# A change to a kernel

A Trainium2 kernel in Tile for eight cores. Each change is traced through the code before it is run; then its result is given, and at the end why.

## The inputs

From the reference program:

~~~python
D_MODEL = 1024
BATCH = 1
SEQ = 256
DEPTH = 1
D_MIX = D_MODEL
ATTN_HEADS = 8
HEAD_DIM = 64
D_ATTN = ATTN_HEADS * HEAD_DIM
CONV_GROUPS = 8
D_CONV = D_MIX - D_ATTN
CONV_WIDTH = 3
IDX_HEADS = 8
IDX_DIM = 64
MAX_TOPK = 256
Q_BLOCK = 128
PEER_HEADS = 8
PEER_KEYS = 128
PEER_EXPERTS = PEER_KEYS * PEER_KEYS
PEER_HALF = 128
PEER_QDIM = 2 * PEER_HALF
PEER_TOPK = 16
EPS = 1e-6
SPLITS = [D_ATTN, D_ATTN, D_ATTN, D_CONV, D_CONV, D_CONV, IDX_HEADS * IDX_DIM, IDX_DIM, IDX_HEADS]
D_IN = sum(SPLITS)
kernel_name = "hybrid_dsa_shortconv_peer_block"
_drawn_inputs = setup_float32
def setup_float32(seed: int = 0) -> dict:
    key = jax.random.key(0)
    ks = jax.random.split(key, 20)
    f32 = jnp.float32
    nrm = lambda k, shape, s: jax.random.normal(k, shape, f32) * s
    return {
        "x": nrm(ks[0], (BATCH, SEQ, D_MODEL), 1.0),
        "c": nrm(ks[1], (BATCH, D_MODEL), 1.0),
        "norm1_w": 1.0 + nrm(ks[2], (D_MODEL,), 0.02),
        "norm2_w": 1.0 + nrm(ks[3], (D_MODEL,), 0.02),
        "w_ada": nrm(ks[4], (D_MODEL, 6 * D_MODEL), D_MODEL ** -0.5),
        "b_ada": nrm(ks[5], (6 * D_MODEL,), 0.02),
        "w_in": nrm(ks[6], (D_MODEL, D_IN), D_MODEL ** -0.5),
        "q_norm_w": 1.0 + nrm(ks[7], (HEAD_DIM,), 0.02),
        "k_norm_w": 1.0 + nrm(ks[8], (HEAD_DIM,), 0.02),
        "conv_w": nrm(ks[9], (CONV_WIDTH, D_CONV), CONV_WIDTH ** -0.5),
        "conv_b": nrm(ks[10], (D_CONV,), 0.01),
        "attn_out_norm_w": 1.0 + nrm(ks[11], (D_ATTN,), 0.02),
        "conv_out_norm_w": 1.0 + nrm(ks[12], (D_CONV,), 0.02),
        "w_out": nrm(ks[13], (D_MIX, D_MODEL), D_MIX ** -0.5),
        "peer_wq": nrm(ks[14], (D_MODEL, PEER_HEADS * PEER_QDIM), D_MODEL ** -0.5),
        "peer_subkeys": nrm(ks[15], (PEER_HEADS, 2, PEER_KEYS, PEER_HALF), PEER_HALF ** -0.5),
        "peer_u": nrm(ks[16], (PEER_EXPERTS, D_MODEL), D_MODEL ** -0.5),
        "peer_v": nrm(ks[17], (PEER_EXPERTS, D_MODEL), PEER_HEADS ** -0.5),
    }
def setup_float32(seed=0):
    import zlib
    import numpy as np
    out = dict(_drawn_inputs(seed))
    spreads = {}
    factors = {'norm2_w': 10.736,
     'q_norm_w': 8.0,
     'k_norm_w': 8.0,
     'conv_b': 8.0,
     'attn_out_norm_w': 12.183,
     'conv_out_norm_w': 13.36}
    for name, (base, spread) in spreads.items():
        noise = np.random.default_rng([zlib.crc32(name.encode()), seed]).standard_normal(out[name].shape)
        drawn = base * np.exp(spread * noise) if base else spread * noise
        out[name] = __import__('jax').numpy.asarray(drawn.astype(out[name].dtype))
    for name, factor in factors.items():
        out[name] = (out[name] * factor).astype(out[name].dtype)
    return out
def setup_inputs():
    return {k: jnp.asarray(v).astype(jnp.bfloat16) for k, v in setup_float32(0).items()}
~~~

## The kernel

This version passes the check below. Parts that the changes do not touch are left out, as marked.

~~~python
import numpy as np
import concourse.bass as bass
from concourse import mybir
ALL = ("core_a", "core_b", "hbm")
BF = mybir.dt.bfloat16
F32 = mybir.dt.float32
OP = mybir.AluOpType
AF = mybir.ActivationFunctionType
AX = mybir.AxisListType
ET = mybir.EngineType
GROUPS = [list(range(8))]
EPS = 1e-6
NEG = -1e30
def input_shard_spec():
    return {
        "c": (None, ALL),
        "w_ada": (ALL, None),
        "conv_w": (None, ALL),
        "conv_b": (ALL,),
        "peer_subkeys": (ALL, None, None, None),
        "peer_u": (ALL, None),
        "peer_v": (ALL, None),
    }
def kernel(tc, ins, outs):
    with tc.manual_schedule(engines={ET.PE, ET.Activation, ET.DVE, ET.SP}):
        body(tc, ins, outs)
def body(tc, ins, outs):
    nc = tc.nc
    V, S, P, PE, SY = nc.vector, nc.scalar, nc.gpsimd, nc.tensor, nc.sync
    def bc(ap, axis, n):
        a = ap.unsqueeze(axis)
        shp = list(a.shape)
        shp[axis] = n
        return a.to_broadcast(shp)
    def gate(inst, dep):
        tc.add_manual_dep(
            inst.ins,
            dep.ins.name,
            mybir.DependencyInfo(mybir.DependencyClass.Sync, mybir.DependencyReason.DATA),
            reason="pace the loads",
        )
    def dperm(ap, k):
        return ap.rearrange("p (m k) -> p k m", k=8)[:, k]
    def exchange(stream, outs_, moves, shared_ins=()):
        with tc.collective(
            replica_groups=GROUPS, shared_outs=outs_, shared_ins=list(shared_ins), sems=1, stream=stream
        ) as cc:
            (recv,) = cc.sems
            total = 0
            start = len(nc.cur_bb.bb.instructions)
            for o, i, kw in moves:
                total += cc.remote_dma_broadcast_einops(o, i, remote_sem=recv, **kw)
            triggers = [i for i in nc.cur_bb.bb.instructions[start:] if isinstance(i, mybir.InstRemoteDMABroadcastHostgenTriggerAnt)]
            extra = dict(acquire_for_writing=list(shared_ins)) if shared_ins else {}
            cc.wait_inc(recv, total, acquire=outs_, **extra)
        return triggers[-1]
    with (
        tc.sbuf_pool(name="sb", bufs=1) as sb,
        tc.sbuf_pool(name="ur", bufs=4) as urp,
        tc.psum_pool(name="psm", bufs=4) as psm,
        tc.psum_pool(name="pst", bufs=2) as pst,
        tc.psum_pool(name="psv", bufs=2) as psv,
    ):
        pools = [sb]
        def t(shape, dt, name, tag=None):
            kw = {"tag": tag} if tag else {}
            return pools[-1].tile(shape, dt, name=name, **kw)
        early = tc.sbuf_pool(name="early", bufs=1)
        ep = early.__enter__()
        def te(shape, dt, name):
            return ep.tile(shape, dt, name=name)
        def mm_ps(name):
            return psm.tile([128, 512], F32, name=name, tag="mm")
        def ac_ps(name):
            return psv.tile([128, 512], F32, name=name, tag="acc")
        def tp_ps(name):
            return pst.tile([128, 1024], BF, name=name, tag="tp")
        c_sb = t([128, 1], BF, "c_sb")
        SY.dma_start(out=c_sb[:], in_=ins["c"][0, :].rearrange("(p o) -> p o", o=1))
        x_sb = te([128, 2, 1024], BF, "x_sb")
        for n in range(2):
            SY.dma_start(out=x_sb[:, n, :], in_=ins["x"][0][128 * n : 128 * n + 128, :])
        wada = te([128, 6144], BF, "wada")
        SY.dma_start(out=wada[:, 0:2048], in_=ins["w_ada"][:, 0:2048])
        vec = t([56, 128], BF, "vec")
        SY.dma_start(out=vec[0:48, :], in_=ins["b_ada"][:].rearrange("(k p) -> k p", p=128))
        SY.dma_start(out=vec[48:56, :], in_=ins["norm1_w"][:].rearrange("(k p) -> k p", p=128))
        pid = SY.partition_id()
        win = ins["w_in"]
        wt = te([128, 8, 520], BF, "wt")
        IQ, IK, Q, K, CC, CB, CX, VV, IW = 0, 64, 128, 192, 256, 320, 384, 448, 512
        def dyn_cols(dst, base, n):
            return SY.dma_start(
                out=wt[:, :, dst : dst + n],
                in_=win[:, bass.ds(pid * n + base, n)].rearrange("(k p) c -> p k c", p=128),
            )
        dyn_cols(IQ, 3072, 64)
        causal = np.where(np.arange(256)[None, :] <= np.arange(256)[:, None], 0.0, NEG).astype(np.float32)
        table = np.full((8, 64, 128), NEG, np.float32)
        for r in range(8):
            table[r, 0:16] = causal[16 * r : 16 * r + 16, 0:128]
            table[r, 16:32] = causal[128 + 16 * r : 144 + 16 * r, 0:128]
            table[r, 48:64] = causal[128 + 16 * r : 144 + 16 * r, 128:256]
        causal_d = nc.inline_tensor(table.reshape(512, 128), name="causal_tab")
        cneg = t([64, 128], F32, "cneg")
        SY.dma_start(out=cneg[:], in_=causal_d[bass.ds(pid * 64, 64), :])
        SY.dma_start(out=wt[:, :, IK : IK + 64], in_=win[:, 3584:3648].rearrange("(k p) c -> p k c", p=128))
        dyn_cols(IW, 3648, 1)
        d_q = dyn_cols(Q, 0, 64)
        dyn_cols(K, 512, 64)
        dyn_cols(VV, 1024, 64)
        dyn_cols(CC, 2048, 64)
        dyn_cols(CX, 2560, 64)
        dyn_cols(CB, 1536, 64)
        wq = t([128, 8, 256], BF, "wq")
        sk = t([128, 2, 128], BF, "sk")
        SY.dma_start(out=sk[:], in_=ins["peer_subkeys"][0].rearrange("h n m -> n h m"))
        SY.dma_start(out=wada[:, 2048:3584], in_=ins["w_ada"][:, 2048:3584])
        d_wq = SY.dma_start(out=wq[:], in_=ins["peer_wq"][:, bass.ds(pid * 256, 256)].rearrange("(k p) c -> p k c", p=128))
        ve2 = t([21, 128], BF, "ve2")
        V.memset(ve2[:], 0.0)
        x_own = t([32, 1024], BF, "x_own")
        for q in range(2):
            SY.dma_start(out=x_own[16 * q : 16 * q + 16, :], in_=ins["x"][0][bass.ds(pid * 16 + 128 * q, 16), :])
        wo = sb.tile([128, 8, 1024], BF, name="wo", tag="wo")
        SY.dma_start(out=wada[:, 3584:6144], in_=ins["w_ada"][:, 3584:6144])
        SY.dma_start(out=wo[:, 4:6, :], in_=ins["w_out"][512:768, :].rearrange("(k p) d -> p k d", p=128))
        d_wo = SY.dma_start(out=wo[:, 6:8, :], in_=ins["w_out"][768:1024, :].rearrange("(k p) d -> p k d", p=128))
        for g in range(2):
            SY.dma_start(
                out=wo[:, 2 * g : 2 * g + 2, :],
                in_=ins["w_out"][256 * g : 256 * g + 256, :].rearrange("(k p) d -> p k d", p=128),
            )
        v_sb = t([128, 16, 1024], BF, "v_sb")
        u_sb = [urp.tile([128, 4, 1024], BF, name=f"u_sb{g}", tag="u") for g in range(4)]
        SY.dma_start(
            out=u_sb[0][:, 0:2], in_=ins["peer_u"][0:256, :].rearrange("(i j) d -> j i d", j=128)
        )
        def load_u(b0, n):
            return [
                SY.dma_start(
                    out=u_sb[b0 // 4][32 * q : 32 * q + 32, b0 % 4 : b0 % 4 + n].rearrange("e i (b d) -> e (i b) d", b=4),
                    in_=ins["peer_u"][128 * b0 : 128 * (b0 + n), 256 * q : 256 * q + 256].rearrange("(b e) d -> e b d", e=32),
                )
                for q in range(4)
            ][0]
        d_u = {b0: load_u(b0, n) for b0, n in ((2, 2), (4, 2), (6, 1), (7, 1), (8, 2), (10, 2), (12, 2), (14, 2))}
        d_v = [
            SY.dma_start(
                out=v_sb[:, 4 * g : 4 * g + 4, :],
                in_=ins["peer_v"][512 * g : 512 * g + 512, :].rearrange("(i j) d -> j i d", j=128),
            )
            for g in range(4)
        ]
        h2 = t([128, 8, 8, 32], BF, "h2")
        xr = t([128, 8, 32], F32, "xr")
        ltrt = t([128, 2, 16, 128], BF, "ltrt")
        lt, rt = ltrt[:, 0], ltrt[:, 1]
        S.preload_act_table_set("natural_log_exp_and_others")
        idf = t([128, 128], F32, "idf")
        P.memset(idf[:], 0.0)
        P.affine_select(
            out=idf[:], in_=idf[:], compare_op=OP.not_equal, fill=1.0, base=0, pattern=[[-1, 128]], channel_multiplier=1
        )
        qa = t([128, 1280], BF, "qa")
        qb = t([64, 1280], BF, "qb")
        V.memset(qa[:], 0.0)
        V.memset(qb[:], 0.0)
        mneg = t([64, 128], BF, "mneg")
        zer = te([128, 256], BF, "zer")
        V.memset(zer[:], 0.0)
        eps_t = t([128, 1], F32, "eps_t")
        V.memset(eps_t[:], EPS)
        onesb = t([128, 128], BF, "onesb")
        V.memset(onesb[:], 1.0 / 512)
        blk64 = t([128, 128], F32, "blk64")
        V.memset(blk64[:], 0.0)
        V.memset(blk64[0:64, 0:64], 1.0 / 64)
        V.memset(blk64[64:128, 64:128], 1.0 / 64)
        up = te([64, 258], BF, "up")
        V.memset(up[:, 0:2], 0.0)
        cnb = t([64, 128], BF, "cnb")
        sel = te([128, 320], F32, "sel")
        P.memset(sel[:], 0.0)
        mask16 = t([128, 16], F32, "mask16")
        def rsqrt(out, in_, scale):
            S.activation(out, in_, AF.Ln, bias=eps_t[0 : out.shape[0]], scale=scale)
            S.activation(out, out, AF.Exp, scale=-0.5)
        def warm(n):
            ps = ac_ps(f"warm{len(warmed)}")
            warmed.append(0)
            for _ in range(n):
                PE.matmul(ps[:, 0:256], lhsT=zer[:, 0:128], rhs=zer[:], start=True, stop=True)
        warmed = []
        V.tensor_reduce(out=mask16[:], in_=idf[:].rearrange("p (h t) -> p t h", t=16), axis=AX.X, op=OP.add)
        idb = t([128, 128], BF, "idb")
        V.tensor_copy(idb[:], idf[:])
        eighth = te([16, 32], BF, "eighth")
        V.memset(eighth[:], 0.0)
        V.tensor_scalar_mul(eighth[:].rearrange("p (b two) -> p b two", two=2)[:, :, 0], idf[0:16, 0:16], 0.125)
        th = t([128, 1], F32, "th")
        silu = t([128, 1], F32, "silu")
        shl = t([128, 2], BF, "shl")
        V.tensor_scalar(out=th[:], in0=c_sb[:], scalar1=-1.0, scalar2=80.0, op0=OP.mult, op1=OP.min)
        S.activation(th[:], th[:], AF.Exp)
        V.tensor_scalar_add(th[:], th[:], 1.0)
        V.reciprocal(th[:], th[:])
        V.tensor_mul(silu[:], th[:], c_sb[:])
        V.tensor_copy(shl[:, 0:1], silu[:])
        V.tensor_sub(shl[:, 1:2], silu[:], shl[:, 0:1])
        def mod_mm(b0, n, name):
            ps = ac_ps("modps" + name)
            if b0 == 0:
                PE.matmul(ps[:, 0:32], lhsT=vec[0:16, :], rhs=eighth[:], start=True, stop=False, skip_group_check=True)
            for b in range(n):
                PE.matmul(
                    ps[:, 2 * b : 2 * b + 2], lhsT=wada[:, (b0 + b) * 128 : (b0 + b + 1) * 128], rhs=shl[:], start=(b0 > 0), stop=True, skip_group_check=(b0 == 0)
                )
            return ps
        def mod_send(ps, n, name, stream):
            part = t([128, n], F32, "modp" + name)
            last = V.tensor_reduce(
                out=part[:], in_=ps[:, 0 : 2 * n].rearrange("p (b two) -> p b two", two=2), axis=AX.X, op=OP.add
            )
            allp = t([128, 8, n], F32, "moda" + name)
            mod_triggers.append(exchange(stream, [allp[:]], [(allp[:], part[:], dict(repeat="R p f -> S p R f"))]))
            return allp, last
        def mod_sum(allp, b0, n, name):
            res = t([128, n], F32, "mod" + name)
            V.tensor_reduce(out=res[:], in_=allp[:].rearrange("p r b -> p b r"), axis=AX.X, op=OP.add)
            if b0:
                V.tensor_add(res[:], res[:], vT[:, b0 : b0 + n])
            return res
# ... lines 234 to 238 left out
        dg = te([128, 2, 2, 128], BF, "dg")
        vps = tp_ps("vps")
        PE.transpose(vps[:, 0:56], vec[:], idb[0:56, 0:56])
        vT = t([128, 56], F32, "vT")
        m1ps = mod_mm(0, 16, "1")
        def diag_hi(n):
            S.activation(dg[:, n, 0, :], idf[:], AF.Identity, scale=rr[:, n : n + 1])
        def diag_lo(n):
            V.scalar_tensor_tensor(
                out=dg[:, n, 1, :], in0=idf[:], scalar=rr[:, n : n + 1], in1=dg[:, n, 0, :], op0=OP.mult, op1=OP.subtract
            )
# ... lines 250 to 259 left out
        diag_lo(1)
        gate(d_q, m1last)
        with tc.issue_after(mod_triggers[0]):
            P.tensor_copy(cnb[:], cneg[:])
        P.dma_start(out=ve2[0:8, :], in_=ins["norm2_w"][:].rearrange("(k p) -> k p", p=128))
        P.dma_start(out=ve2[8:12, :], in_=ins["attn_out_norm_w"][:].rearrange("(k p) -> k p", p=128))
        P.dma_start(out=ve2[12:16, :], in_=ins["conv_out_norm_w"][:].rearrange("(k p) -> k p", p=128))
        P.dma_start(out=ve2[16:19, 0:64], in_=ins["conv_w"][:, :])
        P.dma_start(out=ve2[19:20, 0:64], in_=ins["conv_b"][:].rearrange("(o p) -> o p", o=1))
        P.dma_start(out=ve2[20:21, 0:64], in_=ins["q_norm_w"][:].rearrange("(o p) -> o p", o=1))
        P.dma_start(out=ve2[20:21, 64:128], in_=ins["k_norm_w"][:].rearrange("(o p) -> o p", o=1))
        V.tensor_copy(vT[:], vps[:, 0:56])
        xps = [mm_ps(f"xps{b}") for b in range(4)]
# ... lines 273 to 287 left out
        iwp = pst.tile([128, 512], F32, name="iwp", tag="tp")
# ... lines 289 to 300 left out
        def dummy(n):
            for _ in range(n):
                PE.matmul(wps_[:, 0:256], lhsT=zer[:, 0:128], rhs=zer[:], start=True, stop=True)
        def h_low(k):
            i_ = PE.matmul(p1[:, 0:256], lhsT=wt[:, k, IQ : IQ + 128], rhs=hl[:, k, :], start=False, stop=(k == 7))
            dummy(1)
            return i_
        order = (0, 2, 4, 6, 1, 3, 5, 7)
        for j, k in enumerate(order):
            xk = xps[k // 2][:, 256 * (k % 2) : 256 * (k % 2) + 256]
            S.activation(hh[:, k, 0:256], xk, AF.Identity, scale=a1[:, k : k + 1])
            V.scalar_tensor_tensor(
                out=hl[:, k, :], in0=xk, scalar=a1[:, k : k + 1], in1=hh[:, k, 0:256], op0=OP.mult, op1=OP.subtract
# ... lines 314 to 333 left out
        hlx = te([128, 2, 2, 128], BF, "hlx")
        hi, lo = hlx[:, :, 0], hlx[:, :, 1]
        p1v = p1[:, 0:256].rearrange("p (q t) -> p q t", q=2)
        iqx = t([128, 2, 2, 8, 16], BF, "iqx")
        iwx = t([128, 2], F32, "iwx")
        def bias_of(ps, m, name):
            b_ = t([m, 1], F32, name)
            V.tensor_reduce(out=b_[:], in_=ps[0:m, 256:258], axis=AX.X, op=OP.add)
            return b_
        S.activation(hi, p1v, AF.Identity, bias=b1[:])
        lo_ = V.scalar_tensor_tensor(out=lo, in0=p1v, scalar=b1[:], in1=hi, op0=OP.add, op1=OP.subtract)
        gate(d_wq, lo_)
        iw = t([128, 3], F32, "iw")
        V.tensor_copy(iw[:], iwp[:, 0:3])
        V.tensor_scalar_add(iw[:, 0:2], iw[:, 0:2], iw[:, 2:3])
        def qv(tile_):
            return tile_.rearrange("p (q s t) -> p q s t", q=2, s=8)
        a2a = dict(rearrange="R p q S t -> S p R q t")
        exchange(
            "iq",
            [iqx[64:128]],
            [
                (iqx[64:128, q], hlx[0:64, q].rearrange("p e (s t) -> p e s t", s=8), dict(rearrange="R p e S t -> S p e R t"))
                for q in (1, 0)
            ],
        )
        exchange("iw", [iwx[:]], [(iwx[:], iw[:, 0:2], dict(rearrange="R (S p) n -> S (R p) n"))])
        def proj_pass(ps, col, m, src, start, stop, ks=range(8)):
            w = 258 if src is hh else 256
            return [
                PE.matmul(
                    ps[0:m, 0:w], lhsT=wt[:, k, col : col + m], rhs=src[:, k, :], start=(start and k == 0), stop=(stop and k == 7)
                )
                for k in ks
            ]
        v2ps = tp_ps("v2ps")
        PE.transpose(v2ps[:, 0:21], ve2[:], idb[0:21, 0:21])
        p2 = mm_ps("p2")
        proj_pass(p2, Q, 128, hh, True, False)
        proj_pass(p2, Q, 128, hl, False, True)
        scps = mm_ps("scps")
        PE.matmul(scps[0:64, 0:128], lhsT=idb[0:64, 0:64], rhs=cnb[:], start=True, stop=False)
        rl = te([128, 384], F32, "rl")
        scp = {}
        for n in (1, 0):
            w = 128 * (n + 1)
            scp[n] = mm_ps(f"scp{n}")
            for i, (a, b) in enumerate(((0, 0), (0, 1), (1, 0))):
                PE.matmul(
                    scp[n][:, 0:w].rearrange("p (q t) -> p q t", t=128),
                    lhsT=iqx[64:128, n, a].rearrange("p r t -> p (r t)"),
                    rhs=hlx[64:128, 0 : n + 1, b],
                    start=(i == 0),
                    stop=(i == 2),
                )
        V.tensor_scalar_mul(
            sel[:, 80:272].rearrange("p (a x) -> p a x", x=96)[:, :, 0:16], bc(mask16[:], 1, 2), iwx[:, 1:2]
        )
        V.tensor_scalar_mul(sel[:, 0:16], mask16[:], iwx[:, 0:1])
        vB = t([128, 21], F32, "vB")
        V.tensor_copy(vB[:], v2ps[:, 0:21])
        V.tensor_scalar_mul(vB[0:64, 20:21], vB[0:64, 20:21], 0.125)
        dw = te([64, 3, 64], BF, "dw")
        for j in range(3):
            V.tensor_scalar_mul(dw[:, j, :], idf[0:64, 0:64], vB[0:64, 16 + j : 17 + j])
        b2 = bias_of(p2, 128, "b2")
        sqq = te([128, 256], F32, "sqq")
        qkb = te([128, 256], F32, "qkb")
        S.activation(sqq[:], p2[:, 0:256], AF.Square, bias=b2[:])
        V.tensor_scalar(out=rl[:, 128:384], in0=scp[1][:, 0:256], scalar1=0.0, scalar2=None, op0=OP.max)
        S.activation(rl[:, 0:128], scp[0][:, 0:128], AF.Relu)
        S.activation(qkb[:], p2[:, 0:256], AF.Identity, bias=b2[:])
        msq = pst.tile([128, 512], F32, name="msq", tag="tp")
        PE.matmul(msq[:, 0:256], lhsT=blk64[:], rhs=sqq[:], start=True, stop=True)
        for j, i in enumerate((1, 2, 0)):
            PE.matmul(
                scps[0:64, 0:128],
                lhsT=sel[:, 64 * i : 64 * i + 64],
                rhs=rl[:, 128 * i : 128 * i + 128],
                start=False,
                stop=(j == 2),
            )
        p3 = ac_ps("p3")
        proj_pass(p3, CC, 128, hh, True, True)
        rep = t([64, 2, 4, 32], BF, "rep")
        P.memset(rep[:], 0.0)
        p4 = ac_ps("p4")
        proj_pass(p4, CX, 64, hh, True, True)
        skT = t([128, 2, 128], BF, "skT")
        wqT = [sb.tile([128, 1024], BF, name=f"wqT{h}", tag=f"lr{h}") for h in range(2)]
        skp = tp_ps("skp")
        for h in range(2):
            PE.transpose(skp[:, 128 * h : 128 * h + 128], sk[:, h, :], idb[:])
        vp = mm_ps("vp")
        for n in range(2):
            for e in range(2):
                for k in range(8):
                    PE.matmul(
                        vp[:, 64 * n : 64 * n + 64],
                        lhsT=hh[:, k, 128 * n : 128 * n + 128] if e == 0 else hh[:, k, 256:257].to_broadcast([128, 128]),
                        rhs=wt[:, k, VV : VV + 64],
                        start=(e == 0 and k == 0),
                        stop=(e == 1 and k == 7),
                    )
        xo = t([128, 8, 32], F32, "xo")
        rn = te([128, 256], F32, "rn")
        qkn = te([128, 256], F32, "qkn")
        qkh = te([128, 256], BF, "qkh")
        qkl = te([128, 256], BF, "qkl")
        v_own = te([128, 2, 64], BF, "v_own")
        cc_sb = te([64, 256], F32, "cc_sb")
        cb_sb = te([64, 256], F32, "cb_sb")
        rsqrt(rn[:], msq[:, 0:256], 1.0)
        kall = t([128, 8, 256], BF, "kall", tag="kall")
        vall = t([128, 8, 128], BF, "vall")
        ycv = t([128, 9, 32], F32, "ycv")
        gath = dict(repeat="R p f -> S p R f")
        def qd(ap):
            return ap.rearrange("p r (q t) -> p r q t", q=2)
        def spread(ap):
            return ap.rearrange("p (r x) -> p r x", x=160)[:, :, 0:32].rearrange("p r (q t) -> p r q t", q=2)
        qk_trigger = []
        def send_qk():
            qk_trigger.append(exchange(
                "qk",
                [kall[:], qa[:], qb[:]],
                [
                    (spread(qa[0:64]), qv(qkh[0:64, :]), a2a),
                    (spread(qa[64:128]), qv(qkh[0:64, :]), a2a),
                    (kall[0:64], qkh[64:128, :], gath),
                    (spread(qb[:]), qv(qkl[0:64, :]), a2a),
                    (kall[64:128], qkl[64:128, :], gath),
                ],
            ))
        cps = mm_ps("cps")
        yc = te([64, 256], F32, "yc")
        cy_sb = te([64, 256], F32, "cy_sb")
        bs = {}
        cx_sb = te([64, 256], F32, "cx_sb")
        def step_b3():
            bs[3] = bias_of(p3, 128, "b3")
            S.activation(cc_sb[:], p3[0:64, 0:256], AF.Identity, bias=bs[3][0:64])
        def step_qkn():
            V.scalar_tensor_tensor(out=qkn[:], in0=qkb[:], scalar=vB[:, 20:21], in1=rn[:], op0=OP.mult, op1=OP.mult)
            S.copy(qkh[:], qkn[:])
        def step_b4():
            b4 = bias_of(p4, 64, "b4")
            S.activation(cx_sb[:], p4[0:64, 0:256], AF.Identity, bias=b4[:])
            P.tensor_mul(up[:, 2:258], cx_sb[:], cc_sb[:])
            S.copy(skT[:], skp[:, 0:256].rearrange("p (h n) -> p h n", h=2))
            S.activation(cb_sb[:], p3[64:128, 0:256], AF.Identity, bias=bs[3][64:128])
            S.copy(v_own[:].rearrange("p n c -> p (n c)"), vp[:, 0:128])
        def step_qkl():
            V.tensor_sub(qkl[:], qkn[:], qkh[:])
            send_qk()
        def step_up():
            for j in range(3):
                PE.matmul(cps[0:64, 0:256], lhsT=dw[:, j, :], rhs=up[:, j : j + 256], start=(j == 0), stop=(j == 2))
            S.copy(wqT[0][:], wqps[0][:])
            S.activation(cy_sb[:], cps[0:64, 0:256], AF.Identity, bias=vB[0:64, 19:20])
            wq_transposes(1)
            S.copy(wqT[1][:], wqps[1][:])
        vc_trigger = []
        def step_yc():
            yc_last = P.tensor_mul(yc[:], cy_sb[:], cb_sb[:])
            vc_trigger.append(exchange(
                "vc",
                [ycv[:]],
                [
                    (qd(ycv[0:64, 1:9]), qv(yc[:]), a2a),
                    (qd(ycv[64:128, 0:8]), qv(yc[:]), a2a),
                ],
            ))
        keep_ps = mm_ps("keep")
        def keep(n):
            for _ in range(n):
                PE.matmul(keep_ps[:, 0:256], lhsT=zer[:, 0:128], rhs=zer[:], start=True, stop=True)
        def wq_transposes(h):
            wp_ = tp_ps(f"wqp{h}")
            for k in range(8):
                PE.transpose(wp_[:, 128 * k : 128 * k + 128], wq[:, k, 128 * h : 128 * h + 128], idb[:])
            wqps[h] = wp_
        wqps = {}
        wqk = t([128, 8, 256], BF, "wqk")
        wqkps = {}
        def wqk_mm(k2):
            ps = mm_ps(f"wqkp{k2}")
            for kk in range(2):
                k = 2 * k2 + kk
                for h in range(2):
                    PE.matmul(
                        ps[:, 256 * kk + 128 * h : 256 * kk + 128 * h + 128],
                        lhsT=dperm(wqT[h][:], k),
                        rhs=skT[:, h, :],
                        start=True,
                        stop=True,
                    )
            wqkps[k2] = ps
        def wqk_copy(k2):
            S.copy(wqk[:, 2 * k2 : 2 * k2 + 2, :], wqkps[k2][:].rearrange("p (k n) -> p k n", k=2))
        sc = te([64, 128], F32, "sc")
        m8 = te([64, 64], F32, "m8")
        scw = te([64, 2, 128], F32, "scw")
        cur = scps[0:64, 0:128]
        for r in range(8):
            V.max(out=m8[:, 8 * r : 8 * r + 8], in_=cur)
            if r < 7:
                nxt = scw[:, r % 2, :]
                V.match_replace(out=nxt, in_to_replace=m8[:, 8 * r : 8 * r + 8], in_values=cur, imm_value=-3e38)
                cur = nxt
            if r == 0:
                S.copy(sc[:], scps[0:64, 0:128])
                step_qkn()
            if r == 1:
                step_qkl()
                step_b3()
            if r == 2:
                step_b4()
                wq_transposes(0)
                m2ps = mod_mm(16, 32, "2")
                step_up()
            if r == 4:
                m2all, m2_last = mod_send(m2ps, 32, "2", "mod2")
                gate(d_wo, m2_last)
                with tc.issue_after(qk_trigger[0]):
                    exchange("va", [vall[:]], [(vall[:], v_own[:].rearrange("p n c -> p (n c)"), gath)])
                step_yc()
            if r == 5:
                for a in range(2):
                    rep_last = V.tensor_copy(rep[32 * a : 32 * a + 32, a], bc(idb[32 * a : 32 * a + 32, 32 * a : 32 * a + 32], 1, 4))
        mb = t([64, 64], F32, "mb")
        mc = t([64, 64], F32, "mc")
        tau = t([64, 1], F32, "tau")
        for a in range(2):
            V.tensor_copy(mb[32 * a : 32 * a + 32], m8[32 - 32 * a : 64 - 32 * a, :])
        V.scalar_tensor_tensor(out=mc[:], in0=m8[:], scalar=-1e29, in1=mb[:, ::-1], op0=OP.max, op1=OP.max)
        V.tensor_reduce(out=tau[:], in_=mc[:], axis=AX.X, op=OP.min)
        V.tensor_scalar(out=mneg[:], in0=sc[:], scalar1=tau[:], scalar2=NEG, op0=OP.is_lt, op1=OP.mult)
        lg = [ac_ps(f"lg{h}") for h in range(2)]
        for h in range(8):
            a, g = h // 4, h % 4
            w = slice(160 * h - 32 * g, 160 * h - 32 * g + 128)
            PE.matmul(lg[a][:, 0:256], lhsT=qa[:, w], rhs=kall[:, h, :], start=(g == 0), stop=False, skip_group_check=True)
        for h in range(8):
            a, g = h // 4, h % 4
            w = slice(160 * h - 32 * g, 160 * h - 32 * g + 128)
            PE.matmul(lg[a][:, 0:256], lhsT=qb[:, w], rhs=kall[0:64, h, :], start=False, stop=False, skip_group_check=True)
        def out_sums(sq, name):
            ps = mm_ps("os" + name)
            for m in range(4):
                PE.matmul(ps[:, 0:32], lhsT=onesb[:], rhs=sq[:, m, :], start=(m == 0), stop=(m == 3))
            return ps
        def out_proj(yw, k0, name, ps=None, ds=range(8)):
            ps = ps or mm_ps("op" + name)
            for d in ds:
                for m in range(4):
                    PE.matmul(
                        ps[:, 32 * d : 32 * d + 32],
                        lhsT=wo[:, k0 + m, 128 * d : 128 * d + 128],
                        rhs=yw[:, m, :],
                        start=(m == 0),
                        stop=(m == 3),
                    )
            return ps
        ycs = ycv[:, 1:9, :].rearrange("p (m two) t -> p m two t", two=2)[:, :, 0, :]
        ywc = t([128, 4, 32], BF, "ywc")
        sqc = t([128, 4, 32], BF, "sqc")
        P.tensor_tensor(out=sqc[:], in0=ycs, in1=ycs, op=OP.mult)
        early.__exit__(None, None, None)
        late = tc.sbuf_pool(name="late", bufs=1, reuse_waits="tile")
        lp = late.__enter__()
        pools.append(lp)
        uT = t([128, 4, 2048, 2], BF, "uT")
        uTf = uT[:].rearrange("p k e two -> p k (e two)").bitcast(F32)
        def u_pe(i):
            up_ = psv.tile([128, 1024], BF, name=f"ups{i}", tag="acc")
            for k in range(8):
                PE.transpose(up_[:, 128 * k : 128 * k + 128], dperm(u_sb[0][:, i, :], k), idb[:])
            for e in range(2):
                S.copy(
                    uT[:, :, 128 * i : 128 * i + 128, e],
                    up_[:].rearrange("p (k two e) -> p k two e", k=4, two=2)[:, :, e],
                )
        def u_dve(i):
            src = u_sb[i // 4][:, i % 4, :].bitcast(F32)
            return V.transpose(
                out=uTf[:, :, 128 * i : 128 * i + 128].rearrange("p k (b e) -> p b k e", b=4),
                in_=src.rearrange("p (b i k) -> p b k i", b=4, k=4),
            )
        mod2 = mod_sum(m2all, 16, 32, "2")
        g1b = bc(mod2[:, 0:8], 2, 32)
        a2 = t([128, 8], F32, "a2")
        V.scalar_tensor_tensor(out=a2[:], in0=mod2[:, 16:24], scalar=1.0, in1=vB[:, 0:8], op0=OP.add, op1=OP.mult)
        nmx = t([128, 2], F32, "nmx")
        pr = t([128, 2, 256], BF, "pr")
        zz = t([128, 2], F32, "zz")
        for h in range(2):
            for a in range(2):
                PE.matmul(
                    lg[h][:, 128 * a : 128 * a + 128],
                    lhsT=rep[:, a].rearrange("p g t -> p (g t)"),
                    rhs=mneg[:],
                    start=False,
                    stop=True,
                    skip_group_check=True,
                )
            V.tensor_reduce(out=nmx[:, h : h + 1], in_=lg[h][:, 0:256], axis=AX.X, op=OP.max, negate=True)
            S.activation(pr[:, h, :], lg[h][:, 0:256], AF.Exp, bias=nmx[:, h : h + 1], accum_out=zz[:, h : h + 1])
        V.tensor_tensor(out=ywc[:], in0=ycs, in1=bc(vB[:, 12:16], 2, 32), op=OP.mult)
        xops = tp_ps("xops")
        for d in range(8):
            PE.transpose(xops[:, 32 * d : 32 * d + 32], x_own[:, 128 * d : 128 * d + 128], idb[0:32, 0:32])
        S.copy(xo[:], xops[:, 0:256].rearrange("p (d t) -> p d t", d=8))
        osc = out_sums(sqc, "c")
        opc = out_proj(ywc, 4, "c")
        g2all = sb.tile([128, 1024], F32, name="g2all", tag="kall")
        g2ps = {}
        def g2_mm(e):
            g2ps[e] = mm_ps(f"g2p{e}")
            for d in range(4):
                for c in range(2):
                    PE.matmul(
                        g2ps[e][:, 128 * d : 128 * d + 128],
                        lhsT=g2hl[:, c, 4 * e + d : 4 * e + d + 1].to_broadcast([128, 128]),
                        rhs=idb[:],
                        start=(c == 0),
                        stop=(c == 1),
                    )
        def g2_copy(e):
            S.copy(g2all[:, 512 * e : 512 * e + 512], g2ps[e][:])
        rc = t([128, 32], F32, "rc")
        rsqrt(rc[:], osc[:, 0:32], 1.0)
        pt = t([128, 4, 128], BF, "pt")
        ptps = []
        for h in range(2):
            V.reciprocal(zz[:, h : h + 1], zz[:, h : h + 1])
            V.tensor_scalar_mul(pr[:, h, :], pr[:, h, :], zz[:, h : h + 1])
            ptp = tp_ps(f"ptp{h}")
            for s in range(2):
                PE.transpose(ptp[:, 128 * s : 128 * s + 128], pr[:, h, 128 * s : 128 * s + 128], idb[:])
            ptps.append(ptp)
        V.tensor_copy(pt[:, 0:2], ptps[0][:, 0:256].rearrange("p (a b) -> p a b", a=2))
        S.copy(pt[:, 2:4], ptps[1][:, 0:256].rearrange("p (a b) -> p a b", a=2))
        def rg_mul(r_, name):
            rg = t([128, 8, 32], F32, "rg" + name)
            V.tensor_tensor(out=rg[:], in0=g1b, in1=bc(r_[:], 1, 8), op=OP.mult)
            return rg
        def op_mul(ps, rg, name):
            s_ = t([128, 8, 32], F32, "ops" + name)
            V.tensor_tensor(out=s_[:], in0=ps[:, 0:256].rearrange("p (d t) -> p d t", d=8), in1=rg[:], op=OP.mult)
            return s_
        rgc = rg_mul(rc, "c")
        ywa = t([128, 4, 32], BF, "ywa")
        sqa = t([128, 4, 32], BF, "sqa")
        for a in range(2):
            yps = ac_ps(f"yps{a}")
            for h in range(4 * a, 4 * a + 4):
                hp = 64 * (h % 2)
                hc = 32 * (h // 2 - 2 * a)
                for s in range(2):
                    PE.matmul(
                        yps[hp : hp + 64, hc : hc + 32],
                        lhsT=vall[:, h, 64 * s : 64 * s + 64],
                        rhs=pt[:, 2 * a + s, 32 * (h % 4) : 32 * (h % 4) + 32],
                        start=(s == 0),
                        stop=(s == 1),
                        tile_position=(0, hp),
                    )
            ypv = yps[:, 0:64].rearrange("p (m t) -> p m t", m=2)
            S.activation(sqa[:, 2 * a : 2 * a + 2], ypv, AF.Square)
            V.tensor_tensor(
                out=ywa[:, 2 * a : 2 * a + 2], in0=ypv, in1=bc(vB[:, 8 + 2 * a : 10 + 2 * a], 2, 32), op=OP.mult
            )
        oc = op_mul(opc, rgc, "c")
        x1c = t([128, 8, 32], F32, "x1c")
        V.tensor_tensor(out=x1c[:], in0=xo[:], in1=oc[:], op=OP.add)
        osa = out_sums(sqa, "a")
        opa = out_proj(ywa, 0, "a")
        ra = t([128, 32], F32, "ra")
        rsqrt(ra[:], osa[:, 0:32], 1.0)
        rga = rg_mul(ra, "a")
        oa = op_mul(opa, rga, "a")
        for k2 in range(4):
            wqk_mm(k2)
        wqk_copy(0)
        xg = t([128, 8, 32], F32, "xg")
        x1 = xg[:, :, 0:32]
        V.tensor_tensor(out=x1, in0=oa[:], in1=x1c[:], op=OP.add)
        sq2 = t([128, 8, 32], BF, "sq2")
        S.activation(sq2[:], x1, AF.Square, scale=0.5**0.5)
        ps2 = mm_ps("ps2")
        for d in range(8):
            PE.matmul(ps2[:, 0:32], lhsT=onesb[:], rhs=sq2[:, d, :], start=(d == 0), stop=(d == 7))
        x1a = t([128, 8, 32], F32, "x1a", tag="x1a")
        V.tensor_tensor(out=x1a[:], in0=x1, in1=bc(a2[:], 2, 32), op=OP.mult)
        g2hl = t([128, 2, 8], BF, "g2hl")
        V.tensor_copy(g2hl[:, 0], mod2[:, 24:32])
        V.tensor_sub(g2hl[:, 1], mod2[:, 24:32], g2hl[:, 0])
        r2 = t([128, 32], F32, "r2")
        rsqrt(r2[:], ps2[:, 0:32], 1.0)
        V.tensor_tensor(out=x1a[:], in0=x1a[:], in1=bc(r2[:], 1, 8), op=OP.mult)
        h2o = t([128, 256], BF, "h2o")
        h2_last = V.tensor_tensor(
            out=h2o[:].rearrange("p (d t) -> p d t", d=8), in0=x1a[:], in1=bc(mod2[:, 8:16], 2, 32), op=OP.add
# ... lines 738 to 766 left out
        for i in range(2, 7):
            u_last = u_dve(i)
            if i == 3:
                gate(d_u[7], u_last)
        wrb = urp.tile([128, 2, 8, 256], BF, name="wrb", tag="u")
        wr = [wrb[:, q] for q in range(2)]
        tailb = urp.tile([128, 4096], BF, name="tailb", tag="u")
        miscb = urp.tile([128, 4096], BF, name="miscb", tag="u")
        wxb = urp.tile([128, 2, 2048], BF, name="wxb", tag="u")
# ... lines 776 to 781 left out
        gw = sb.tile([128, 2, 16, 256], BF, name="gw", tag="wo")
        gt = gw[:, 0]
        s_sb = []
        for q in range(2):
            s = t([128, 2, 128], F32, f"s{q}")
            S.copy(s[:], sps[q][:, 0:256].rearrange("p (h n) -> p h n", h=2))
            s_sb.append(s)
        S.copy(x1s[:], xsp[:, 0:256].rearrange("p (q d) -> p q d", q=2))
        aps = {}
        def a_mm(b):
# ... lines 792 to 803 left out
        def a_gelu(b):
            return S.activation(gt[:, 2 * b : 2 * b + 2, :], aps[b][:].rearrange("p (i t) -> p i t", i=2), AF.Gelu_apprx_tanh)
        rt_ = [{}, {}]
        def one_hot(q, r, h):
            d, s = rt_[q], s_sb[q]
            dst = d["rsrc"][:, r, :] if h == 0 else d["lsrc"][:, 4 + r, :]
            P.tensor_scalar(
                out=dst,
                in0=s[:, h, :],
                scalar1=d["st"][:, h, r : r + 1],
                scalar2=d["e8"][:, h, r : r + 1],
                op0=OP.is_equal,
                op1=OP.mult,
            )
        def route_front(q):
# ... lines 819 to 832 left out
            for h in range(2):
                S.activation(e8[:, h, :], st[:, h, 0:4], AF.Exp, bias=nst[:, h : h + 1])
            for h in range(2):
                S.activation(ed[:, h, :], s[:, h, :], AF.Exp, bias=nst[:, h : h + 1])
            for r in range(4):
                for h in range(2):
# ... lines 839 to 860 left out
            zs = d["zs"] = t([128, 1], F32, f"zs{q}")
            S.activation(ez[:], v16[:], AF.Exp, bias=nst[:, 2:3], accum_out=zs[:])
            tn = t([128, 1], F32, f"tn{q}")
            yield
# ... lines 865 to 890 left out
        def w_mm(q, b, eng):
            sl = slice(64 * q, 64 * q + 64)
            if b == 0:
                wxs[q] = wxb[:, q].rearrange("p (s i e) -> p s i e", s=8, i=16)
            wps = mm_ps(f"wps{q}_{b}")
            for e in range(4):
                PE.matmul(
                    wps[:, 128 * e : 128 * e + 128], lhsT=lt[sl, 4 * b + e, :], rhs=rt[sl, 4 * b + e, :], start=True, stop=True
                )
            src = wps[:].rearrange("j (e s i) -> j s i e", e=4, s=8)
            dst = wxs[q][:, :, :, 4 * b : 4 * b + 4]
            return V.tensor_copy(dst, src) if eng is V else S.copy(dst, src)
        def w_send(q):
            return exchange(
                f"wx{q}",
                [wr[q]],
                [(wr[q], wxs[q].rearrange("j s i e -> j s (i e)"), dict(rearrange="R j S f -> S j R f"))],
            )
# ... lines 909 to 916 left out
        last0 = route_tail(0)
        gate(d_v[1], last0)
        for b in range(4):
            a_mm(b)
# ... lines 921 to 929 left out
        for b in range(6, 8):
            a_mm(b)
            a_gelu(b - 1)
            if b == 6:
                with tc.issue_after(wx_trigger):
                    last1 = route_tail(1)
                gate(d_v[2], last1)
        a_gelu(7)
        accs = {}
        def gate_mul(q):
            wg = gw[:, 1, :, 128 * q : 128 * q + 128]
            wrv = wr[q].rearrange("j r (i e) -> j i r e", i=16)
            gtv = gt[:, :, 128 * q : 128 * q + 128].rearrange("j i (r e) -> j i r e", r=8)
            wgv = wg.rearrange("j i (h r e) -> j h i r e", h=2, r=4)
            for b in range(4):
                isl = slice(4 * b, 4 * b + 4)
                for h in range(2):
                    V.tensor_tensor(out=wgv[:, h, isl], in0=wrv[:, isl, h::2], in1=gtv[:, isl, h::2], op=OP.mult)
        def v_mm(q, half, i0=0, i1=16):
            wg = gw[:, 1, :, 128 * q : 128 * q + 128]
            if i0 == 0:
                accs[q, half] = mm_ps(f"acc{q}_{half}") if q else ac_ps(f"acc{q}_{half}")
            acc = accs[q, half]
            for i in range(i0, i1):
                rhs = v_sb[:, i, :].rearrange("p (s h f) -> p h s f", s=8, h=2)[:, half]
                PE.matmul(acc[:].rearrange("p (s f) -> p s f", s=8), lhsT=wg[:, i, :], rhs=rhs, start=(i == 0), stop=(i == 15))
        outf = [tailb[:, 1024 * q : 1024 * q + 1024].rearrange("p (r h d) -> p r h d", r=8, h=2) for q in range(2)]
        g2v = g2all[:].rearrange("p (s h f) -> p h s f", s=8, h=2)
        def part_of(q, half):
            poff = 512 * (2 * q + half)
            return miscb[:, poff : poff + 512].rearrange("p (s f) -> p s f", s=8)
        def send_part(q, half):
            part = part_of(q, half)
            off = 2048 + 512 * (2 * q + half)
            prs = tailb[:, off : off + 512].rearrange("p (r d) -> p r d", r=8)
            exchange(f"out{q}{half}", [prs], [(prs, part, dict(rearrange="R p S f -> S p R f"))])
            return prs
        def v_out(q, half):
            acc = accs[q, half][:].rearrange("p (s f) -> p s f", s=8)
            V.tensor_tensor(out=part_of(q, half), in0=acc, in1=g2v[:, half], op=OP.mult)
            return send_part(q, half)
        def v_last(q, half):
            wg = gw[:, 1, :, 128 * q : 128 * q + 128]
            part = part_of(q, half)
            for c, n in enumerate((6, 2)):
                cs = slice(6 * c, 6 * c + n)
                acc = ac_ps("accl0") if c == 0 else mm_ps("accl1")
                av = acc[:, 0 : 64 * n].rearrange("p (s f) -> p s f", s=n)
                for i in range(16):
                    rhs = v_sb[:, i, :].rearrange("p (s h f) -> p h s f", s=8, h=2)[:, half, cs]
                    PE.matmul(av, lhsT=wg[:, i, :], rhs=rhs, start=(i == 0), stop=(i == 15))
                V.tensor_tensor(out=part[:, cs], in0=av, in1=g2v[:, half, cs], op=OP.mult)
            return send_part(q, half)
        def v_fin(q, half, prs, on_pe):
            dsl = slice(64 * half, 64 * half + 64)
            finb = t([128, 64], BF, f"finb{q}{half}")
            if on_pe:
                ps = mm_ps("fsum")
                PE.matmul(ps[:, 0:64], lhsT=idb[:], rhs=x1h[:], start=True, stop=False)
                PE.matmul(ps[:, 0:64], lhsT=idb[:], rhs=x1l[:], start=False, stop=False)
                for r in range(8):
                    PE.matmul(ps[:, 0:64], lhsT=idb[:], rhs=prs[:, r, :], start=False, stop=(r == 7))
                V.tensor_copy(finb[:], ps[:, 0:64])
            else:
# ... lines 994 to 997 left out
        def store(q):
            SY.dma_start(
                out=outs[0][0].rearrange("(h g a) d -> g h a d", h=2, g=2)[q],
                in_=outf[q].rearrange("p r h d -> p (r h d)"),
            )
# ... lines 1003 to 1029 left out
~~~

## The check

Each version is built for the chip and then run in the instruction-level simulator with its race detector on. The run must end, and the outputs must be finite and agree with the reference within bounds. A version can fail by a data race, a semaphore race, a deadlock, NaN or inf, wrong values, a read of memory that it has not written, or a refusal by the build. The simulator fills memory that was never written with NaN and refuses most reads of bytes that still belong to an earlier tile. Tile gives a tile its slot at its first write; tiles of one tag take their slots in the order in which the code first writes them, while other ready work may be reordered; a deadlock over slots is found when the kernel is built.

## Change 1, to the kernel above

~~~diff
--- before.py
+++ after.py
@@ -126,11 +126,8 @@
         SY.dma_start(out=wada[:, 3584:6144], in_=ins["w_ada"][:, 3584:6144])
         SY.dma_start(out=wo[:, 4:6, :], in_=ins["w_out"][512:768, :].rearrange("(k p) d -> p k d", p=128))
         d_wo = SY.dma_start(out=wo[:, 6:8, :], in_=ins["w_out"][768:1024, :].rearrange("(k p) d -> p k d", p=128))
-        for g in range(2):
-            SY.dma_start(
-                out=wo[:, 2 * g : 2 * g + 2, :],
-                in_=ins["w_out"][256 * g : 256 * g + 256, :].rearrange("(k p) d -> p k d", p=128),
-            )
+        SY.dma_start(out=wo[:, 0, :], in_=ins["w_out"][0:128, :])
+        d_wo0 = SY.dma_start(out=wo[:, 1:4, :], in_=ins["w_out"][128:512, :].rearrange("(k p) d -> p k d", p=128))
         v_sb = t([128, 16, 1024], BF, "v_sb")
         u_sb = [urp.tile([128, 4, 1024], BF, name=f"u_sb{g}", tag="u") for g in range(4)]
         SY.dma_start(
@@ -424,6 +421,7 @@
         skp = tp_ps("skp")
         for h in range(2):
             PE.transpose(skp[:, 128 * h : 128 * h + 128], sk[:, h, :], idb[:])
+        m2ps = mod_mm(16, 32, "2")
         vp = mm_ps("vp")
         for n in range(2):
             for e in range(2):
@@ -489,13 +487,17 @@
         def step_up():
             for j in range(3):
                 PE.matmul(cps[0:64, 0:256], lhsT=dw[:, j, :], rhs=up[:, j : j + 256], start=(j == 0), stop=(j == 2))
+            S.activation(cy_sb[:], cps[0:64, 0:256], AF.Identity, bias=vB[0:64, 19:20])
+            wq_transposes(0)
             S.copy(wqT[0][:], wqps[0][:])
-            S.activation(cy_sb[:], cps[0:64, 0:256], AF.Identity, bias=vB[0:64, 19:20])
-            wq_transposes(1)
-            S.copy(wqT[1][:], wqps[1][:])
+            xops = tp_ps("xops")
+            for d in range(8):
+                PE.transpose(xops[:, 32 * d : 32 * d + 32], x_own[:, 128 * d : 128 * d + 128], idb[0:32, 0:32])
+            S.copy(xo[:], xops[:, 0:256].rearrange("p (d t) -> p d t", d=8))
         vc_trigger = []
         def step_yc():
             yc_last = P.tensor_mul(yc[:], cy_sb[:], cb_sb[:])
+            gate(d_wo0, yc_last)
             vc_trigger.append(exchange(
                 "vc",
                 [ycv[:]],
@@ -549,10 +551,8 @@
                 step_b3()
             if r == 2:
                 step_b4()
-                wq_transposes(0)
-                m2ps = mod_mm(16, 32, "2")
                 step_up()
-            if r == 4:
+            if r == 3:
                 m2all, m2_last = mod_send(m2ps, 32, "2", "mod2")
                 gate(d_wo, m2_last)
                 with tc.issue_after(qk_trigger[0]):
@@ -620,6 +620,7 @@
                 out=uTf[:, :, 128 * i : 128 * i + 128].rearrange("p k (b e) -> p b k e", b=4),
                 in_=src.rearrange("p (b i k) -> p b k i", b=4, k=4),
             )
+        wq_transposes(1)
         mod2 = mod_sum(m2all, 16, 32, "2")
         g1b = bc(mod2[:, 0:8], 2, 32)
         a2 = t([128, 8], F32, "a2")
@@ -640,10 +641,7 @@
             V.tensor_reduce(out=nmx[:, h : h + 1], in_=lg[h][:, 0:256], axis=AX.X, op=OP.max, negate=True)
             S.activation(pr[:, h, :], lg[h][:, 0:256], AF.Exp, bias=nmx[:, h : h + 1], accum_out=zz[:, h : h + 1])
         V.tensor_tensor(out=ywc[:], in0=ycs, in1=bc(vB[:, 12:16], 2, 32), op=OP.mult)
-        xops = tp_ps("xops")
-        for d in range(8):
-            PE.transpose(xops[:, 32 * d : 32 * d + 32], x_own[:, 128 * d : 128 * d + 128], idb[0:32, 0:32])
-        S.copy(xo[:], xops[:, 0:256].rearrange("p (d t) -> p d t", d=8))
+        S.copy(wqT[1][:], wqps[1][:])
         osc = out_sums(sqc, "c")
         opc = out_proj(ywc, 4, "c")
         g2all = sb.tile([128, 1024], F32, name="g2all", tag="kall")
~~~

### Trace

1. Hunks, in order.
- (a) The `wo` loads for k 0..3 are re-split into `wo[:, 0, :]` and `wo[:, 1:4, :]`; the second is named `d_wo0`. Tag "wo", SY queue.
- (b) `m2ps = mod_mm(16, 32, "2")` moves up between `skp` and `vp`. PSUM tag "acc", two slots.
- (c) `step_up` now runs cps matmuls, `cy_sb`, `wq_transposes(0)`, `wqT[0]` copy, then `xops` and the `xo` copy. Tag "tp", two slots.
- (d) `gate(d_wo0, yc_last)` is new.
- (e) At r == 2 the transposes and `mod_mm` are removed; the mod2, va and yc sends move from r == 4 to r == 3.
- (f) `wq_transposes(1)` moves to just before `mod_sum`.
- (g) The late `xops` block is replaced by the `wqT[1]` copy.

2. Hunk (a), indices. `out_proj` reads `wo[:, k0 + m, ...]` as row 128k + p of `w_out`. `wo[:, 0, :]` from rows 0:128 gives k = 0. `w_out[128:512]` has 384 rows, and "(k p) d -> p k d" with p = 128 gives three k values into slots 1, 2, 3: row 128 goes to k = 1 p = 0, row 511 to k = 3 p = 127. All eight slots are still covered once, counting 4:6 and 6:8. Values and coverage match the old split.

3. Hunk (b), readiness of operands. The matmuls read `wada` columns (16..47)*128, that is 2048..6143, and `shl`. The columns come from `wada[:, 2048:3584]` and `wada[:, 3584:6144]`. On SY these stand before `d_wo`, the first load gated on `m2_last`. The last gate ahead of the second one is `gate(d_wq, lo_)`, and `lo_` reads `p1`, which PE finishes well before `skp`. So the load does not wait for anything produced by these matmuls.

4. Hunk (b), slots. The acc tiles are first written in the order p3, p4, modps2, lg0, lg1, as before; only the place in PE's stream changes. With two slots, modps2 waits for p3 or p4 to be freed. Question: does that free depend on PE work behind it? PE is under `manual_schedule`, so `vp` and `cps` stand behind modps2.
- p4 readers: `b4 = bias_of(p4, ...)` on DVE and the `cx_sb` activation on ACT.
- p3 readers: `bs[3]`, the `cc_sb` activation, and the `cb_sb` activation.

5. ACT order up to those reads: `rsqrt(rn)`, `sc` copy, `qkh`, `cc_sb`, `cx_sb`, `skT`, `cb_sb`, then `v_own`. The only one reading `vp` is `v_own`, and it comes after `cb_sb`. `skT` reads `skp`, transposed before modps2. `rn` reads `msq`, also earlier.

6. DVE order: r = 0 max and match_replace on `scps`, `qkn`; r = 1 max and match_replace, `qkl`, `b3`; r = 2 max and match_replace, `b4`. `scps` got its last matmul before `p3`. `qkl` waits for ACT's `qkh`, which waits for `qkn`. Nothing here needs `vp` or `cps`. PE stalls at modps2 until ACT and DVE pass the r = 2 reads, then goes on to `vp`, which releases `v_own`. The suspected cycle is absent, though the stall is real.

7. Next acc tiles: `lg0` and `lg1` need both slots. modps2 is freed by the `tensor_reduce` in `mod_send` at r == 3 on DVE; the other slot was freed in step 4. That reduce precedes the lg matmuls in code, and needs only PE's modps2, ahead of lg on PE. The matmuls keep `start=(b0 > 0)`, True for every pair of columns; each pair is a single matmul with no later accumulation, so the bank-wide bit clearing stated in the Trainium skill's PSUM page does not spoil finished data.

8. mm slots: `vp` follows p2, scps, scp1, scp0 as before. Readers of p2 (`b2`, `sqq`, `qkb`) and of scp1/scp0 (the `rl` ops) are all emitted before the r loop and do not need later PE results, so a slot comes free. `cps` follows `vp` as before.

9. Hunk (c), PE and tp slots. tp order is now msq, skp, wqp0, xops, wqp1, ptp0, ptp1.
- wqp0: needs msq or skp freed. `rsqrt(rn)` frees msq and `skT` frees skp, both earlier on ACT.
- xops: takes the other slot, free since both readers have passed.
- wqp1: needs wqp0 or xops freed; `S.copy(wqT[0])` and `S.copy(xo)` are emitted in `step_up`, at r == 2.
- ptp0 can take the remaining slot; ptp1 needs wqp1 or ptp0 freed, and wqp1 is freed by `S.copy(wqT[1])`, which ACT reaches after the two Exp activations and before `rsqrt(rc)`. Those Exps need lg and `rep` matmuls, which PE issues before ptp0.
No wait points backwards.

10. Hunk (c), names and data. `xo` is made before the step functions run, `wqps` and `wq_transposes` before the loop. `x_own` is loaded on SY after `d_wq` and before the `wo` loads; `idb` is written at the start. `wq` is loaded by `d_wq`, gated only on `lo_`. `xops` is now local to `step_up`, and no printed later line names it. The transposes fill columns 32d..32d+31, d = 0..7, and the copy reads 0..255: fully written. ACT reads PSUM and writes SBUF, which is legal.

11. `cy_sb` reads `cps`, written by the three matmuls directly ahead of it in `step_up`. `wqT[0]` is read by `wqk_mm`, far later.

12. Hunk (d). `yc_last = P.tensor_mul(yc[:], cy_sb[:], cb_sb[:])`; all operands are SBUF, so GpSimd may read them. The gated load stands earlier on SY's in-order stream than yc's tracing. Question: does `yc_last` need any SY load behind `d_wo0`? Behind it are the `u_sb` and `v_sb` loads. `cy_sb` needs `cps`, hence `up`, `dw` and `vB` (`ve2` is loaded through `P.dma_start`); `cb_sb` needs p3, hence `wt` and `hh`. PE ahead of `cps` needs `wada`, also ahead on SY. None is a u or v load. `u_pe` and `u_dve` are called only after the loop as printed. SY stops at `d_wo` until `m2_last`, then at `d_wo0` until `yc_last`; neither depends on the other load.

13. Pool's other work near yc: the va exchange held behind `qk_trigger[0]`, and the mod2 exchange. They need `v_own`, the qk operands and `part`, none from SY's later loads. Whatever their order against yc, no edge leads back to SY behind `d_wo0`.

14. Hunk (e). `qk_trigger[0]` is filled at r == 1, before r == 3. `m2ps` is assigned before the loop. At r == 3 `v_own`, `yc` and `cb_sb` all have their writers emitted at r == 2. `vall`, `ycv` and the mod2 receive tile keep their streams, counts and single use, so recv totals do not change.

15. Hunks (f), (g). `wqT[1]` is written before `wqk_mm(0)`, which comes after `out_proj(ywa, ...)`. The matching reads of `vall` and `kall` are untouched. PSUM tiles do not belong to `early`, so its exit is indifferent to wqp1. Lines 738-766 are left out and may hold `u_pe` calls; they come after all the moved code.

16. Weighing. The riskiest new access is modps2's first write into an acc slot ahead of `vp` on PE; it is closed by the `cx_sb` and `cb_sb` activations standing before the `v_own` copy in `step_b4`. Second is the gate from a Pool operation onto SY, closed by yc needing no later load. No race, unwritten read or value change was found. The forecast is a pass, with some doubt left for slot handling not visible in the printed lines.

Verdict before the run: it passes the check (chance of passing: 84 in 100).

### Result

The version passed the check.

## Why change 1 passed

A near version deadlocked:

~~~text
concourse.bass_interp.DeadlockException: Deadlock detected!
Tile xops_780 (needed by I-781, InstMatmult from kernel.py::641) is waiting for a slot of tag 'tp' of pool 'pst' (bufs=2); all of that tag's slots are held by skp_768, wqp1_771.
If the tiles on a line above must be live at the same time, raise bufs= for their tag or give some of them another tag.
Core 0, ins I-172, InstDMACopy from kernel.py::138 deadlocked waiting for instruction I-1037, InstStreamTranspose from kernel.py::611 to complete in instruction I-172
Core 0, ins I-173, InstDMACopy from kernel.py::138 deadlocked waiting for instruction I-172, InstDMACopy from kernel.py::138 to start in instruction I-173
[cut]
~~~

From that version to this one:

~~~diff
--- before.py
+++ after.py
@@ -419,4 +419,7 @@
         skT = t([128, 2, 128], BF, "skT")
         wqT = [sb.tile([128, 1024], BF, name=f"wqT{h}", tag=f"lr{h}") for h in range(2)]
+        skp = tp_ps("skp")
+        for h in range(2):
+            PE.transpose(skp[:, 128 * h : 128 * h + 128], sk[:, h, :], idb[:])
         m2ps = mod_mm(16, 32, "2")
         vp = mm_ps("vp")
@@ -476,4 +479,5 @@
             S.activation(cx_sb[:], p4[0:64, 0:256], AF.Identity, bias=b4[:])
             P.tensor_mul(up[:, 2:258], cx_sb[:], cc_sb[:])
+            S.copy(skT[:], skp[:, 0:256].rearrange("p (h n) -> p h n", h=2))
             S.activation(cb_sb[:], p3[64:128, 0:256], AF.Identity, bias=bs[3][64:128])
             S.copy(v_own[:].rearrange("p n c -> p (n c)"), vp[:, 0:128])
@@ -487,4 +491,8 @@
             wq_transposes(0)
             S.copy(wqT[0][:], wqps[0][:])
+            xops = tp_ps("xops")
+            for d in range(8):
+                PE.transpose(xops[:, 32 * d : 32 * d + 32], x_own[:, 128 * d : 128 * d + 128], idb[0:32, 0:32])
+            S.copy(xo[:], xops[:, 0:256].rearrange("p (d t) -> p d t", d=8))
         vc_trigger = []
         def step_yc():
@@ -613,4 +621,5 @@
                 in_=src.rearrange("p (b i k) -> p b k i", b=4, k=4),
             )
+        wq_transposes(1)
         mod2 = mod_sum(m2all, 16, 32, "2")
         g1b = bc(mod2[:, 0:8], 2, 32)
@@ -633,13 +642,4 @@
             S.activation(pr[:, h, :], lg[h][:, 0:256], AF.Exp, bias=nmx[:, h : h + 1], accum_out=zz[:, h : h + 1])
         V.tensor_tensor(out=ywc[:], in0=ycs, in1=bc(vB[:, 12:16], 2, 32), op=OP.mult)
-        skp = tp_ps("skp")
-        for h in range(2):
-            PE.transpose(skp[:, 128 * h : 128 * h + 128], sk[:, h, :], idb[:])
-        wq_transposes(1)
-        xops = tp_ps("xops")
-        for d in range(8):
-            PE.transpose(xops[:, 32 * d : 32 * d + 32], x_own[:, 128 * d : 128 * d + 128], idb[0:32, 0:32])
-        S.copy(xo[:], xops[:, 0:256].rearrange("p (d t) -> p d t", d=8))
-        S.copy(skT[:], skp[:, 0:256].rearrange("p (h n) -> p h n", h=2))
         S.copy(wqT[1][:], wqps[1][:])
         osc = out_sums(sqc, "c")
~~~

The weakest place is the PSUM tag "tp" of pool `pst`, which has two slots for `skp`, `wqp0`, `xops`, `wqp1`, `ptp0` and `ptp1`. In this version every third tile finds a slot whose last reader stands earlier on ACT. `S.copy(skT[:], ...)` in `step_b4` frees `skp` before `step_up`. There `S.copy(wqT[0][:], wqps[0][:])` precedes the `xops` transposes, and `S.copy(xo[:], ...)` follows them at once. `wqp1` is first written later in the code, and `S.copy(wqT[1][:], wqps[1][:])` frees it ahead of `rsqrt(rc[:], ...)`.

The near version wrote `skp`, `wqp1` and `xops` together, with the ACT copies after them in the order `xo`, `skT`, `wqT[1]`. The message names it: `xops_780` waits for a slot of 'tp', held by `skp_768` and `wqp1_771`. Their releases stand on ACT behind the copy of `xops` itself, and the kernel's `manual_schedule` lists Activation, so that order holds. The waits of I-172 and I-173 are likely consequences: a load paced by a later DVE transpose, and a load that waits for that one to start.

The deciding rule, from the message and code: on a reader's engine that `manual_schedule` lists, the read of a tile that needs a slot must not stand ahead of the reads that free that slot.

On a chip. No chip run of this version is shown, and a pass in the simulator leaves that open.

The trace in hindsight. The forecast was right. Step 9 decided it: it lists the tp order and finds the ACT copy freeing each slot, with `skT` already passed and `xo` copied inside `step_up`. Steps 4 to 6 do the same for the "acc" slots.

Step 14 is false where it says "`yc` and `cb_sb` all have their writers emitted at r == 2": `yc` is written by `P.tensor_mul` in `step_yc`, called at r == 3, ahead of its own exchange. Only `v_own` and `cb_sb` are written at r == 2. The conclusion stands.

The pass settles step 16's doubt over slot handling in the left-out lines. Step 15 leaves some of them open: `u_pe`, whose tile takes an "acc" slot, may be called there. Step 4 does not rest on them, since every line from `p3` to `lg1` is printed.

To carry over. When transposes that share a two-slot PSUM tag are moved on manually scheduled engines, write out the tag's first writes beside the reader engine's copies, and check that each third tile's slot is freed by a copy standing before that tile's own.
